# A change to a kernel

A Trainium2 kernel in Tile for eight cores. Each change is traced through the code before it is run; then its result is given, and at the end why.

## The inputs

From the reference program:

~~~python
D_MODEL = 1024
BATCH = 1
SEQ = 1024
DEPTH = 2
N_A = max(1, DEPTH // 2)
N_B = DEPTH - N_A
D_CONV = D_MODEL
CONV_K = 3
N_HEADS = 16
HEAD_DIM = D_MODEL // N_HEADS
D_ATTN = N_HEADS * HEAD_DIM
Q_BLOCK = 128
EPS = 1e-6
kernel_name = "yoco_shortconv_stickbreaking_adaln"
_drawn_inputs = setup_float32
def setup_float32(seed: int = 0) -> dict:
    key = jax.random.key(0)
    ks = jax.random.split(key, 20)
    D = D_MODEL
    nrm = lambda k, shape, s: jax.random.normal(k, shape, jnp.float32) * s
    return {
        "x": nrm(ks[0], (BATCH, SEQ, D), 1.0),
        "c": nrm(ks[1], (BATCH, D), 1.0),
        "a_mod_w": nrm(ks[2], (N_A, D, 3 * D), 0.02),
        "a_mod_b": nrm(ks[3], (N_A, 3 * D), 0.01),
        "a_norm_g": 1.0 + nrm(ks[4], (N_A, D), 0.02),
        "a_w_in": nrm(ks[5], (N_A, D, 4 * D_CONV), D ** -0.5),
        "a_conv_w": nrm(ks[6], (N_A, CONV_K, D_CONV), CONV_K ** -0.5),
        "a_w_out": nrm(ks[7], (N_A, D_CONV, D), D_CONV ** -0.5),
        "kv_mod_w": nrm(ks[8], (D, 2 * D), 0.02),
        "kv_mod_b": nrm(ks[9], (2 * D,), 0.01),
        "kv_norm_g": 1.0 + nrm(ks[10], (D,), 0.02),
        "w_kv": nrm(ks[11], (D, 2 * D_ATTN), D ** -0.5),
        "b_mod_w": nrm(ks[12], (N_B, D, 3 * D), 0.02),
        "b_mod_b": nrm(ks[13], (N_B, 3 * D), 0.01),
        "b_norm_g": 1.0 + nrm(ks[14], (N_B, D), 0.02),
        "b_w_qz": nrm(ks[15], (N_B, D, 2 * D_ATTN), D ** -0.5),
        "b_w_out": nrm(ks[16], (N_B, D_ATTN, D), D_ATTN ** -0.5),
        "final_norm_g": 1.0 + nrm(ks[17], (D,), 0.02),
    }
def setup_float32(seed=0):
    import zlib
    import numpy as np
    out = dict(_drawn_inputs(seed))
    spreads = {}
    factors = {'a_mod_b': 3.91,
     'a_norm_g': 3.72,
     'kv_mod_b': 8.0,
     'kv_norm_g': 8.0,
     'b_mod_b': 8.0,
     'b_norm_g': 8.0,
     'final_norm_g': 2.885}
    for name, (base, spread) in spreads.items():
        noise = np.random.default_rng([zlib.crc32(name.encode()), seed]).standard_normal(out[name].shape)
        drawn = base * np.exp(spread * noise) if base else spread * noise
        out[name] = __import__('jax').numpy.asarray(drawn.astype(out[name].dtype))
    for name, factor in factors.items():
        out[name] = (out[name] * factor).astype(out[name].dtype)
    return out
def setup_inputs():
    return {k: jnp.asarray(v).astype(jnp.bfloat16) for k, v in setup_float32(0).items()}
~~~

## The kernel

This version passes the check below. Parts that the changes do not touch are left out, as marked.

~~~python
from concourse import mybir, bass
AF = mybir.ActivationFunctionType
OP = mybir.AluOpType
AX = mybir.AxisListType
bf = mybir.dt.bfloat16
f16 = mybir.dt.float16
f32 = mybir.dt.float32
RG = [list(range(8))]
EPS = 1e-6
def input_shard_spec():
    ax = ("core_a", "core_b", "hbm")
    return {
# ... lines 13 to 19 left out
def kernel(tc, ins, outs):
    nc = tc.nc
    ins = {k: t[tuple(slice(None) for _ in t.shape)] for k, t in ins.items()}
    PS = bass.MemoryType.PSUM
    with (
        tc.tile_pool(name="sb", bufs=1) as sb,
        tc.tile_pool(name="wk", bufs=2) as wk,
        tc.tile_pool(name="pbig", bufs=2, space=PS) as pbig,
        tc.tile_pool(name="pt", bufs=2, space=PS) as pt,
        tc.tile_pool(name="pm", bufs=1, space=PS) as pmm,
        tc.manual_schedule(),
    ):
# ... lines 32 to 34 left out
        def bulk(dst, src, depth=3):
            d = nc.sync.dma_start(out=dst, in_=src)
            if len(queue) >= depth:
                tc.add_manual_dep(
                    d.ins, queue[-depth].ins.name,
                    mybir.DependencyInfo(mybir.DependencyClass.Sync, mybir.DependencyReason.DATA),
                    reason="bounds the transfers in flight",
                )
            queue.append(d)
            return d
# ... lines 45 to 48 left out
        warm0 = sb.tile([1, 1], f32, name="warm0")
        nc.vector.memset(warm0[:], 0.0)
# ... lines 51 to 53 left out
        nc.scalar.activation(warm0[:], warm0[:], AF.Silu)
        vecs = sb.tile([16, 128], bf, name="vecs")
        vecs2 = sb.tile([16, 128], bf, name="vecs2")
        nc.scalar.dma_start(out=vecs[0:8, :], in_=rows8(ins["c"][0]))
        bmoda = sb.tile([1, 384], bf, name="bmoda")
        nc.scalar.dma_start(out=bmoda[:], in_=ins["a_mod_b"])
        nc.scalar.dma_start(out=vecs[8:16, :], in_=rows8(ins["a_norm_g"][0]))
        wam = sb.tile([128, 8, 384], bf, name="wam", tag="s6")
        amw = kxn(ins["a_mod_w"][0])
        for k0, k1 in ((0, 3), (3, 6), (6, 8)):
            bulk(wam[:, k0:k1], amw[:, k0:k1])
        pid = nc.sync.partition_id()
        hh = (pid >> 2).with_bounds(min_val=0, max_val=1)
        g4 = (pid & 3).with_bounds(min_val=0, max_val=3)
        xtt = sb.tile([128, 4, 1024], bf, name="xtt", tag="s8x")
        xh = sb.tile([4, 1024], bf, name="xh")
        def load_x(s, j):
            bulk(xtt[:, 2 * s + j, :], x[bass.ds(hh * 256 + (512 * s + 128 * j), 128), :])
        wins = [sb.tile([128, 8, 2, 256], bf, name=f"win{i}", tag=("s8a", "s8b")[i]) for i in range(2)]
        winv = ins["a_w_in"][0].rearrange("(a p) (g c) -> p a g c", p=128, g=4)
        def load_win(i, j):
            src = (2, 1, 3, 0)[2 * i + j]
            for k0 in (0, 4):
                bulk(wins[i][:, k0:k0 + 4, j], winv[:, k0:k0 + 4, src, bass.ds(g4 * 256, 256)])
        load_x(0, 0)
        load_x(0, 1)
        load_win(0, 0)
        load_win(0, 1)
        load_x(1, 0)
        load_x(1, 1)
        nc.sync.dma_start(out=xh[0:2, :], in_=x[bass.ds(hh * 254, 2), :])
        nc.sync.dma_start(out=xh[2:4, :], in_=x[bass.ds(hh * 256 + 510, 2), :])
        cwr = sb.tile([3, 256], bf, name="cwr")
        nc.sync.dma_start(out=cwr[:], in_=ins["a_conv_w"][0][:, bass.ds(g4 * 256, 256)])
        load_win(1, 0)
        load_win(1, 1)
        wkm = sb.tile([128, 8, 640], bf, name="wkm")
        kmw = kxn(ins["kv_mod_w"])
        bmw = kxn(ins["b_mod_w"][0])
        nc.sync.dma_start(out=vecs2[0:8, :], in_=rows8(ins["kv_norm_g"]))
        nc.sync.dma_start(out=vecs2[8:16, :], in_=rows8(ins["b_norm_g"][0]))
# ... lines 95 to 104 stand in the diff
        wao = sb.tile([128, 8, 1024], bf, name="wao", tag="s16")
        aow = kxn(ins["a_w_out"][0])
        for o in range(4):
            for k0 in (0, 4):
                bulk(wao[:, k0:k0 + 4, o * 256:(o + 1) * 256], aow[:, k0:k0 + 4, o * 256:(o + 1) * 256])
# ... lines 110 to 118 stand in the diff
            nc.sync.dma_start(
                out=gfin[c * 32:(c + 1) * 32, :],
                in_=ins["final_norm_g"][c * 256:(c + 1) * 256].unsqueeze(0).broadcast_to([32, 256]),
            )
        ident = sb.tile([128, 128], bf, name="ident")
        nc.gpsimd.memset(ident[:], 0.0)
        nc.gpsimd.affine_select(
            out=ident[:], in_=ident[:], compare_op=OP.not_equal, fill=1.0, base=0,
            pattern=[[-1, 128]], channel_multiplier=1,
        )
        identh = sb.tile([128, 128], f16, name="identh")
        nc.gpsimd.tensor_copy(identh[:], ident[:])
        mneg = sb.tile([128, 128], bf, name="mneg")
        nc.gpsimd.memset(mneg[:], 0.0)
        nc.gpsimd.affine_select(
            out=mneg[:], in_=mneg[:], compare_op=OP.is_ge, fill=-1e30, base=-1,
            pattern=[[-1, 128]], channel_multiplier=1,
        )
        mhalf = sb.tile([128, 1], f32, name="mhalf")
        nc.gpsimd.memset(mhalf[:], -0.5)
        ones = sb.tile([128, 128], f32, name="ones")
        nc.gpsimd.memset(ones[:], 1.0)
        onesq = sb.tile([128, 128], bf, name="onesq")
        nc.gpsimd.memset(onesq[:], 1.0)
        onesb = sb.tile([128, 2], bf, name="onesb")
        nc.gpsimd.memset(onesb[:, 0:1], 1.0)
        nc.gpsimd.memset(onesb[:, 1:2], 0.0)
        zero1 = sb.tile([128, 1], f32, name="zero1")
        nc.gpsimd.memset(zero1[:], 0.0)
        quad = sb.tile([128, 4, 32], f32, name="quad")
        nc.gpsimd.tensor_tensor(quad[:, 0], ident[:, 0:32], ident[:, 32:64], OP.add)
        nc.gpsimd.tensor_tensor(quad[:, 1], ident[:, 64:96], ident[:, 96:128], OP.add)
        nc.gpsimd.tensor_tensor(quad[:, 0], quad[:, 0], quad[:, 1], OP.add)
        for c in range(1, 4):
            nc.gpsimd.tensor_copy(quad[:, c], quad[:, 0])
        def keep_warm(n):
            ps = pmm.tile([128, 512], f32, name="mm")
            for _ in range(n):
                nc.tensor.matmul(ps[:], ident[:], idle[:], start=True, stop=True)
        flags = sb.tile([128, 8], f32, name="flags")
        nc.gpsimd.memset(flags[:, 0:4], 0.0)
        nc.gpsimd.memset(flags[:, 4:8], 1.0)
        def rstd_of(ssq, n, name):
            ms = wk.tile([n, 1], f32, name=f"ms{name}")
            nc.vector.tensor_scalar(ms[:], ssq, 1.0 / 1024, EPS, op0=OP.mult, op1=OP.add)
            r = wk.tile([n, 1], f32, name=f"r{name}")
            nc.gpsimd.tensor_tensor(r[:], ms[:], mhalf[0:n, :], OP.pow)
            return r
        def hilo(src, shape, name):
            hl = sb.tile([*shape, 2], bf, name=name)
            nc.vector.tensor_copy(hl[..., 0], src)
            nc.vector.tensor_tensor(hl[..., 1], src, hl[..., 0], OP.subtract)
            return hl
        def interleave(*gens):
            gens = list(gens)
            while gens:
                gens = [g for g in gens if next(g, g) is not g]
        def opened(dsts):
            cm = tc.collective(replica_groups=RG, shared_outs=dsts, sems=len(dsts))
            cc = cm.__enter__()
            left = [len(dsts)]
            def sender(k):
                def send(src, **pattern):
                    inc = cc.remote_dma_broadcast_einops(dsts[k], src, remote_sem=cc.sems[k], **pattern)
                    cc.wait_inc(cc.sems[k], inc, acquire=[dsts[k]])
                    left[0] -= 1
                    if not left[0]:
                        cm.__exit__(None, None, None)
                return send
            return [sender(k) for k in range(len(dsts))]
# ... lines 189 to 196 stand in the diff
        SCATTER = dict(rearrange="R p S f -> S p R f")
        vc = sb.tile([128, 38], f32, name="vc")
        fl = sb.tile([128, 1], f32, name="fl")
        nc.vector.tensor_copy(fl[:], flags[:, bass.ds(vid, 1)])
        keep_warm(5)
        pv = pt.tile([128, 64], bf, name="t")
        nc.tensor.transpose(pv[:, 0:8], vecs[0:8, :], ident[0:8, 0:8])
        sc = sb.tile([128, 8], f32, name="sc")
        nc.scalar.activation(sc[:], pv[:, 0:8], AF.Silu)
        sc2 = hilo(sc[:], [128, 8], "sc2")
        keep_warm(3)
        def modulate(w, nblk, bias, name, send):
            ps = pt.tile([128, nblk, 2], f32, name="t")
            for j in range(nblk):
                for k in range(8):
                    nc.tensor.matmul(ps[:, j, :], w[:, k, j * 128:(j + 1) * 128], sc2[:, k, :], start=(k == 0), stop=False)
                nc.tensor.matmul(
                    ps[:, j, :], bias[0:1, j * 128:(j + 1) * 128], onesb[0:1, :], start=False, stop=True
                )
            m = sb.tile([128, nblk], f32, name=name)
            nc.vector.tensor_reduce(m[:], ps[:], axis=AX.X, op=OP.add)
            send(m[:], **GATHER)
        modulate(wam, 3, bmoda, "moda", send_mod1)
        moda = modall[0][:].rearrange("p r j -> p (r j)")
        gsa = sb.tile([128, 8], f32, name="gsa")
        sha = moda[:, 0:8]
        gatea = moda[:, 16:24]
        hT = sb.tile([128, 8, 516], bf, name="hT", tag="s8h")
        def normed(rows, n):
            junk = wk.tile([n, 1024], bf, name="junk")
            ssq = wk.tile([n, 1], f32, name="ssqx")
            nc.scalar.activation(junk[:], rows, AF.Square, accum_out=ssq[:])
            r = wk.tile([n, 1], f32, name="rx")
            nc.gpsimd.tensor_scalar(r[:], ssq[:], 1024 * EPS, None, op0=OP.add)
            nc.gpsimd.tensor_tensor(r[:], r[:], mhalf[0:n, :], OP.pow)
            xn = wk.tile([n, 1024], bf, name="xn")
            nc.vector.tensor_scalar(xn[:], rows, r[:], 32.0, op0=OP.mult, op1=OP.mult)
            return xn
        def modulated(dst, src, k):
            if k < 4:
                nc.scalar.activation(dst, src, AF.Identity, scale=gsa[:, k:k + 1], bias=sha[:, k:k + 1])
            else:
                nc.vector.tensor_scalar(dst, src, gsa[:, k:k + 1], sha[:, k:k + 1], op0=OP.mult, op1=OP.add)
        def transposed_x(p, xn):
# ... lines 241 to 252 stand in the diff
                            ps[:, j, cb * 256:cb * 256 + 256], wins[i][:, k, j, cb * 128:cb * 128 + 128],
                            hT[:, k, 4 + s * 256:260 + s * 256], start=(n == 0), stop=(n == 7),
                        )
        def halo():
            ph = pmm.tile([128, 2, 2, 4], f32, name="po")
            for j in range(2):
                for cb in range(2):
                    for k in range(8):
                        nc.tensor.matmul(
                            ph[:, j, cb, :], wins[0][:, k, j, cb * 128:cb * 128 + 128], hT[:, k, 0:4],
                            start=(k == 0), stop=(k == 7),
                        )
            uh = sb.tile([128, 2, 4], f32, name="uh")
            nc.vector.tensor_copy(uh[:], ph[:, 0])
            ch = sb.tile([128, 2, 4], f32, name="ch")
# ... lines 268 to 282 stand in the diff
            nc.scalar.copy(u[:], p1[:, 0])
            nc.vector.tensor_tensor(
                cu[:, s, :, 2:258], p1[:, 1].rearrange("p (a b) -> p a b", a=2), u[:].rearrange("p (a b) -> p a b", a=2), OP.mult
            )
        def silu_z(p2):
            sz = wk.tile([128, 512], f32, name="sz")
            nc.scalar.activation(sz[:], p2[:, 0], AF.Silu)
            return sz
        last_y = [None]
        def send_y(s, p2, csz, send):
            y = wk.tile([128, 8, 2, 32], bf, name="y", tag="k1")
            last_y[0] = nc.vector.tensor_tensor(
                y[:], p2[:, 1].rearrange("p (c S t) -> p S c t", c=2, S=8), csz[:].rearrange("p (c S t) -> p S c t", c=2, S=8), OP.mult
            )
            send(y[:].rearrange("p r c t -> p r (c t)"), **SCATTER)
        def out_a(px, s, half):
            yr = yrs[s]
            for o in range(4):
                for k in range(8):
                    nc.tensor.matmul(
                        px[:, o, :], wao[:, k, (half * 4 + o) * 128:(half * 4 + o + 1) * 128],
                        yr[:].rearrange("p (a g) c t -> p g c a t", a=2)[:, k // 2, k % 2], start=(k == 0), stop=(k == 7)
                    )
        sqs = [sb.tile([128, 8, 64], bf, name=f"sq{s}") for s in range(2)]
        def residual(px, s, half):
            o = slice(half * 4, half * 4 + 4)
            x1 = x1T[s]
            for j in range(4):
                k = half * 4 + j
                nc.vector.scalar_tensor_tensor(
                    x1[:, k], px[:, j], gatea[:, k:k + 1], xoT[:, k, s * 64:(s + 1) * 64], OP.mult, OP.add
                )
            nc.scalar.activation(sqs[s][:, o], x1[:, o], AF.Square)
        def rstd_1(s):
            pss = pbig.tile([64, 1], f32, name="big")
            for k in range(8):
                nc.tensor.matmul(pss[:], sqs[s][:, k, :], onesb[:, 0:1], start=(k == 0), stop=(k == 7))
            return rstd_of(pss[:], 64, "1")
        def spread(r):
            dg = wk.tile([64, 64], f32, name="dg")
            nc.vector.tensor_scalar(dg[:], ident[0:64, 0:64], r[:], None, op0=OP.mult)
            prb = pbig.tile([128, 64], f32, name="big")
            nc.tensor.matmul(prb[:], ones[0:64, :], dg[:], start=True, stop=True)
            return prb
        last_xn1 = [None]
        def send_x(s, prb, send):
            xn1 = wk.tile([128, 8, 64], bf, name="xn1", tag="k1")
            last_xn1[0] = nc.vector.tensor_tensor(xn1[:], x1T[s][:], prb[:].unsqueeze(1).broadcast_to([128, 8, 64]), OP.mult)
            send(xn1[:].rearrange("p k t -> p (k t)"), **GATHER)
        keep_warm(5)
        p0a = pt.tile([128, 4, 256], bf, name="t")
        p0b = pt.tile([128, 4, 256], bf, name="t")
        xn0 = normed(xtt[:, 0, :], 128)
        xn1 = normed(xtt[:, 1, :], 128)
        pv2 = pmm.tile([128, 64], bf, name="po")
        nc.tensor.transpose(pv2[:, 0:16], vecs[0:16, :], ident[0:16, 0:16])
        nc.vector.tensor_copy(vc[:, 8:16], pv2[:, 8:16])
        for j, xn in ((0, xn0), (1, xn1)):
            for k in (4, 0, 5, 1, 6, 2, 7, 3):
                p = p0a if k < 4 else p0b
                nc.tensor.transpose(p[:, k % 4, j * 128:j * 128 + 128], xn[:, k * 128:(k + 1) * 128], ident[:])
        keep_warm(3)
        nc.vector.scalar_tensor_tensor(gsa[:], moda[:, 8:16], 1.0, vc[:, 8:16], OP.add, OP.mult)
        for k in range(8):
            modulated(hT[:, k, 4:260], (p0a if k < 4 else p0b)[:, k % 4, :], k)
        xn2 = normed(xtt[:, 2, :], 128)
        xn3 = normed(xtt[:, 3, :], 128)
        xnh = normed(xh[:], 4)
        p1 = pbig.tile([128, 2, 512], f32, name="big")
        proj_a(p1, 0, (0, 1), 0)
        gated_c(0, p1)
        p2 = pt.tile([128, 8, 128], bf, name="t")
        transposed_x(p2, xn2)
        p3 = pt.tile([128, 8, 128], bf, name="t")
        transposed_x(p3, xn3)
        ph = pmm.tile([128, 8, 4], bf, name="po")
        for k in range(8):
            nc.tensor.transpose(ph[:, k, :], xnh[:, k * 128:(k + 1) * 128], ident[0:4, 0:4])
        hh1 = sb.tile([128, 8, 4], f32, name="hh1")
        nc.vector.tensor_tensor(hh1[:], ph[:], gsa[:].unsqueeze(2).broadcast_to([128, 8, 4]), OP.mult)
        nc.vector.tensor_tensor(hT[:, :, 0:4], hh1[:], sha.unsqueeze(2).broadcast_to([128, 8, 4]), OP.add)
        pv3 = pmm.tile([128, 64], bf, name="mm")
        for cb in range(2):
            nc.tensor.transpose(pv3[:, cb * 4:cb * 4 + 3], cwr[:, cb * 128:(cb + 1) * 128], ident[0:3, 0:3])
        nc.vector.tensor_copy(vc[:, 32:38].rearrange("p (j c) -> p c j", c=2), pv3[:, 0:8].rearrange("p (c j) -> p c j", c=2)[:, :, 0:3])
        pz = pbig.tile([128, 2, 512], f32, name="big")
        proj_a(pz, 1, (0,), 0)
        for j, p in ((0, p2), (1, p3)):
            for k in range(8):
                dst, src = hT[:, k, 260 + 128 * j:388 + 128 * j], p[:, k, :]
                if j == 0:
# ... lines 374 to 398 stand in the diff
        nc.scalar.copy(xoT[:], po[:])
# ... lines 400 to 413 stand in the diff
                scale = (gsb if g < 2 else gsk)[:, k:k + 1]
                if eng is nc.scalar:
# ... lines 416 to 425 stand in the diff
                tc.add_manual_dep(
                    d.ins, after.ins.name,
                    mybir.DependencyInfo(mybir.DependencyClass.Sync, mybir.DependencyReason.DATA),
# ... lines 429 to 473 stand in the diff
                if nfold[0] < 16:
                    k, c = nfold[0] // 2, nfold[0] % 2
# ... lines 476 to 483 stand in the diff
        nc.gpsimd.memset(vT[:, 0:1], 0.0)
        dvT = sb.tile([128, 1024], f16, name="dvT")
        dv = sb.tile([128, 8, 128], f16, name="dv")
        zs = sb.tile([128, 1024], f32, name="zs")
        ps_z, sgz = {}, {}
        def project(ps, h, g):
            cols = slice(h * 512, h * 512 + 512)
            for k in range(8):
                if k == 4:
                    yield
                rhs = xall[h][:, :, k, :].rearrange("p r (a t) -> p a r t", a=2)
                nc.tensor.matmul(ps[:], wpf[:, g, k, :], rhs, start=(k == 0), stop=(k == 7))
            bias = b2[:, g:g + 1]
            if g == 0:
                nc.scalar.activation(qT[:, cols], ps[:], AF.Identity, bias=bias)
            elif g == 2:
                nc.scalar.activation(kT[:, cols], ps[:], AF.Identity, bias=bias)
            elif g == 3:
                c0 = h * 512
                nc.scalar.activation(vT[:, c0 + 1:c0 + 513], ps[:], AF.Identity, bias=bias)
            else:
                ps_z[h], sgz[h] = ps, wk.tile([128, 512], f32, name="sgz", tag="u")
                nc.scalar.activation(sgz[h][:], ps[:], AF.Sigmoid, bias=bias)
        def turn_v(h):
            c0 = h * 512
            p = pt.tile([128, 4, 128], f16, name="t")
            for j in range(4):
                nc.tensor.transpose(p[:, j, :], dvT[:, c0 + j * 128:c0 + (j + 1) * 128], identh[:])
            nc.scalar.copy(dv[:, h * 4:h * 4 + 4, :], p[:])
        sbuf = [sb.tile([128, 2, 1024], f32, name=f"sbuf{i}", tag=("s8a", "s8b")[i]) for i in range(2)]
        Pt = sb.tile([128, 3, 2, 1024], f16, name="Pt", tag="s8x")
        aTb = sb.tile([128, 2, 2, 8, 128], f16, name="aTb", tag="s8h")
        falls = sb.tile([128, 4, 8, 256], bf, name="falls", tag="s16")
        gTs = [sb.tile([128, 8, 32], bf, name=f"gT{h}") for h in range(4)]
        grs = [sb.tile([128, 8, 32], bf, name=f"gr{h}") for h in range(4)]
        ORDER = (3, 2, 5, 4, 7, 6, 1, 0)
        def weigh(i):
            u = ORDER.index(i)
            n = 128 * (i + 1)
            zt = [pbig.tile([128, 1024], f32, name="big") for _ in range(2)]
            for c0 in range(0, n, 512):
# ... lines 525 to 527 left out
                    rows = slice(e * 64, e * 64 + 64)
                    nc.tensor.matmul(zt[e][:, c0:c1], qT[rows, i * 128:(i + 1) * 128], kT[rows, c0:c1], start=True, stop=not last)
                if last:
                    for e in range(2):
                        nc.tensor.matmul(zt[e][:, n - 128:n], ident[:], mneg[:], start=False, stop=True)
            for e in range(2):
                nc.scalar.activation(sbuf[u % 2][:, e, 0:n], zt[e][:, 0:n], AF.Sigmoid, scale=-0.125)
        def stick(i, e):
            u = ORDER.index(i)
            n = 128 * (i + 1)
            P, s = Pt[:, u % 3, e, 0:n], sbuf[u % 2][:, e, 0:n]
            nc.vector.tensor_tensor_scan(P[:, ::-1], s[:, ::-1], zero1[:].broadcast_to([128, n]), 1.0, OP.mult, OP.add)
            nc.gpsimd.affine_select(
                out=P[:, n - 128:n], in_=P[:, n - 128:n], compare_op=OP.is_ge, fill=0.0, base=-1,
                pattern=[[-1, 128]], channel_multiplier=1,
            )
        def turn(i):
            u = ORDER.index(i)
            for e in range(2):
                P = Pt[:, u % 3, e, :]
                p = pt.tile([128, 8, 128], f16, name="t")
                for j in range(i + 1):
                    nc.tensor.transpose(p[:, j, :], P[:, j * 128:(j + 1) * 128], identh[:])
                nc.scalar.copy(aTb[:, u % 2, e, 0:i + 1, :], p[:, 0:i + 1, :])
        def apply(i):
            u = ORDER.index(i)
            po = pmm.tile([128, 128], f32, name="po")
            nc.tensor.matmul(po[:], identh[:], vT[:, i * 128:(i + 1) * 128], start=True, stop=False)
            for j in range(i + 1):
                for e in range(2):
                    rows = slice(e * 64, e * 64 + 64)
                    nc.tensor.matmul(po[rows, :], dv[:, j, rows], aTb[:, u % 2, e, j, :], start=False, stop=(j == i))
            pos[i] = po
        pos = {}
        def gate(i):
            po = pos.pop(i)
            S0 = (i % 2) * 4
            nc.vector.tensor_tensor(
# ... lines 566 to 572 stand in the diff
            fall = falls[:, n]
            ps = (pbig if slot == "big" else pmm).tile([128, 256], f32, name=slot)
            for k in range(8):
                for c in range(4):
                    nc.tensor.matmul(
                        ps[c * 32:c * 32 + 32, :], gr[:, k, :], wbo[:, k, c * 256:c * 256 + 256], start=(k == 0), stop=False,
                        tile_position=(0, c * 32),
                    )
            for j in range(2):
                for q in range(2):
                    for c in range(4):
                        nc.tensor.matmul(
                            ps[c * 32:c * 32 + 32, j * 128:(j + 1) * 128], x1hl[s][:, c * 2 + j, a * 32:a * 32 + 32, q], ident[:],
                            start=False, stop=(j == 1 and q == 1), tile_position=(0, c * 32),
                        )
            junk = wk.tile([128, 256], bf, name="junk2", tag="junk")
            ssq = wk.tile([128, 1], f32, name="ssqf")
            nc.scalar.activation(junk[:], ps[:], AF.Square, accum_out=ssq[:])
            yield
            pss = pt.tile([128, 1], f32, name="t")
            nc.tensor.matmul(pss[:], quad[:].rearrange("p a b -> p (a b)"), ssq[:], start=True, stop=True)
            r = rstd_of(pss[:], 128, "f")
            yield
            fin = wk.tile([128, 256], bf, name="fin")
            nc.vector.scalar_tensor_tensor(fin[:], ps[:], r[:], gfin[:], OP.mult, OP.mult)
            senders[4 + n](fin[:], **GATHER)
            ov = out.rearrange("(n r t) f -> n t r f", n=4, r=8)
            for c in range(4):
                (nc.scalar if n == 0 and c % 2 else nc.sync).dma_start(
# ... lines 602 to 607 stand in the diff
                key = arg[0:2]
# ... lines 609 to 614 stand in the diff
            elif op == "S":
                nc.vector.scalar_tensor_tensor(zs[:, i * 512:i * 512 + 512], ps_z[i][:], b2[:, 1:2], sgz[i][:], OP.add, OP.mult)
            elif op == "V":
                turn_v(i)
            elif op == "Z":
                weigh(i)
            elif op == "C":
                stick(i, int(arg[1]))
            elif op == "T":
                turn(i)
            elif op == "A":
                apply(i)
            elif op == "g":
                gate(i)
            elif op == "X":
                senders[i](gTs[i][:], **SCATTER)
            elif op == "F":
                if i not in parts:
                    parts[i] = finish(i, arg[2:])
                next(parts[i], None)
            elif op == "K":
# ... lines 636 to 645 stand in the diff
~~~

## The check

Each version is built for the chip and then run in the instruction-level simulator with its race detector on. The run must end, and the outputs must be finite and agree with the reference within bounds. A version can fail by a data race, a semaphore race, a deadlock, NaN or inf, wrong values, a read of memory that it has not written, or a refusal by the build. The simulator fills memory that was never written with NaN and refuses most reads of bytes that still belong to an earlier tile. Tile gives a tile its slot at its first write; tiles of one tag take their slots in the order in which the code first writes them, while other ready work may be reordered; a deadlock over slots is found when the kernel is built. The race detector takes semaphore waits and drains, with what follows from them, as order. Queue order serves between TensorE's matmuls and transposes, except in the row-tile case below; on another engine it does not order a compute instruction's write after an earlier compute instruction's read, whatever the distance. It also counts as data races, when nothing orders them, two engines on one PSUM bank and 32-partition quadrant, reads included; two matmuls from different row tiles of one tiling mode into one bank and quadrant; and two Pool instructions in which different Q7 cores both read or both write the same 16 partitions, the cores being counted from each operand's start partition. A wait on an engine's compute instruction covers its earlier compute instructions. Most reads of SBUF or PSUM bytes last written under another tensor's name are refused, padding included.

## Change 1, to the kernel above

~~~diff
--- before.py
+++ after.py
@@ -95,10 +95,6 @@
         bmodb = sb.tile([1, 640], bf, name="bmodb")
         nc.sync.dma_start(out=bmodb[:, 0:256], in_=ins["kv_mod_b"].unsqueeze(0))
         nc.sync.dma_start(out=bmodb[:, 256:640], in_=ins["b_mod_b"])
-        for k0 in (0, 4):
-            bulk(wkm[:, k0:k0 + 4, 0:256], kmw[:, k0:k0 + 4])
-        for k0, k1 in ((0, 3), (3, 6), (6, 8)):
-            bulk(wkm[:, k0:k1, 256:640], bmw[:, k0:k1])
         xo = sb.tile([128, 1024], bf, name="xo")
         for s in range(4):
             nc.sync.dma_start(out=xo[32 * s:32 * s + 32, :], in_=x[bass.ds(pid * 32 + 256 * s, 32), :])
@@ -110,9 +106,14 @@
         wp = sb.tile([128, 8, 4, 128], bf, name="wp")
         wqv = ins["b_w_qz"][0].rearrange("(a p) (g c) -> p a g c", p=128, g=2)
         wkv = ins["w_kv"].rearrange("(a p) (g c) -> p a g c", p=128, g=2)
+        for k0 in (0, 4):
+            bulk(wkm[:, k0:k0 + 4, 0:256], kmw[:, k0:k0 + 4])
+        for k0, k1 in ((0, 3), (3, 6), (6, 8)):
+            bulk(wkm[:, k0:k1, 256:640], bmw[:, k0:k1])
         for g in (2, 0, 3, 1):
             v = wqv[:, :, g] if g < 2 else wkv[:, :, g - 2]
-            bulk(wp[:, :, g], v[:, :, bass.ds(pid * 128, 128)])
+            for k0 in (0, 4):
+                bulk(wp[:, k0:k0 + 4, g], v[:, k0:k0 + 4, bass.ds(pid * 128, 128)])
         wbo = sb.tile([128, 8, 1024], bf, name="wbo")
         gfin = sb.tile([128, 256], bf, name="gfin")
         for c in range(4):
@@ -189,8 +190,8 @@
         yrs = [sb.tile([128, 8, 2, 32], bf, name=f"yr{h}") for h in range(2)]
         xall = [sb.tile([128, 8, 8, 64], bf, name=f"xall{h}") for h in range(2)]
         modall = [sb.tile([128, 8, n], f32, name=f"modall{n}") for n in (3, 5)]
-        send_mod1, send_y0, send_mod2, send_y1, send_x0, send_x1 = opened(
-            [modall[0][:], yrs[0][:].rearrange("p r c t -> p r (c t)"), modall[1][:], yrs[1][:].rearrange("p r c t -> p r (c t)")]
+        send_mod1, send_mod2, send_y0, send_y1, send_x0, send_x1 = opened(
+            [t[:] for t in modall] + [t[:].rearrange("p r c t -> p r (c t)") for t in yrs]
             + [t[:].rearrange("p r k t -> p r (k t)") for t in xall]
         )
         GATHER = dict(repeat="R p f -> S p R f")
@@ -241,12 +242,11 @@
             for k in range(8):
                 nc.tensor.transpose(p[:, k], xn[:, k * 128:(k + 1) * 128], ident[:])
         xoT = sb.tile([128, 8, 128], bf, name="xoT")
-        cwd = sb.tile([128, 6, 128], bf, name="cwd")
         cu = sb.tile([128, 2, 2, 258], bf, name="cu")
         x1T = [sb.tile([128, 8, 64], f32, name=f"x1T{h}") for h in range(2)]
         x1hl = []
-        def proj_a(ps, i, js, s):
-            for cb in range(2):
+        def proj_a(ps, i, js, s, cbs=(0, 1)):
+            for cb in cbs:
                 for n, k in enumerate((4, 0, 5, 1, 6, 2, 7, 3)):
                     for j in js:
                         nc.tensor.matmul(
@@ -268,15 +268,17 @@
             nc.vector.tensor_tensor(ch[:], ph[:, 1], uh[:], OP.mult)
             nc.vector.tensor_scalar(cu[:, 0, :, 0:2], ch[:, :, 0:2], fl[:], None, op0=OP.mult)
             nc.vector.tensor_copy(cu[:, 1, :, 0:2], ch[:, :, 2:4])
-        def conv(s, sz):
-            pc = pmm.tile([128, 512], f32, name=("mm", "po")[s])
+        cvs = [sb.tile([128, 2, 256], f32, name=f"cv{s}") for s in range(2)]
+        def conv(s, j):
             for cb in range(2):
-                for j in range(3):
-                    nc.tensor.matmul(
-                        pc[:, cb * 256:cb * 256 + 256], cwd[:, 2 * j + cb], cu[:, s, cb, j:j + 256], start=(j == 0), stop=(j == 2)
-                    )
+                w, src, acc = vc[:, 32 + 2 * j + cb:33 + 2 * j + cb], cu[:, s, cb, j:j + 256], cvs[s][:, cb]
+                if j == 2:
+                    nc.vector.tensor_scalar(acc, src, w, None, op0=OP.mult)
+                else:
+                    nc.vector.scalar_tensor_tensor(acc, src, w, acc, OP.mult, OP.add)
+        def gated_z(s, sz):
             csz = wk.tile([128, 512], f32, name="csz")
-            nc.vector.tensor_tensor(csz[:], pc[:], sz[:], OP.mult)
+            nc.vector.tensor_tensor(csz[:], cvs[s][:].rearrange("p a b -> p (a b)"), sz[:], OP.mult)
             return csz
         def gated_c(s, p1):
             u = wk.tile([128, 512], f32, name="u")
@@ -374,25 +376,16 @@
                     nc.scalar.activation(dst, src, AF.Identity, scale=gsa[:, k:k + 1], bias=sha[:, k:k + 1])
                 else:
                     nc.vector.tensor_scalar(dst, src, gsa[:, k:k + 1], sha[:, k:k + 1], op0=OP.mult, op1=OP.add)
-        for j in range(6):
-            nc.vector.tensor_scalar(cwd[:, j], ident[:], vc[:, 32 + j:33 + j], None, op0=OP.mult)
         sz0 = silu_z(pz)
+        conv(0, 2)
         halo()
+        conv(0, 1)
+        conv(0, 0)
         proj_a(pz, 1, (1,), 0)
-        csz = conv(0, sz0)
+        csz = gated_z(0, sz0)
         send_y(0, pz, csz, send_y0)
         p1 = pbig.tile([128, 2, 512], f32, name="big")
-        proj_a(p1, 0, (0, 1), 1)
-        gated_c(1, p1)
-        modulate(wkm, 5, bmodb, "mod2", send_mod2)
-        mod2 = modall[1]
-        mkv = sb.tile([128, 16], f32, name="mkv")
-        mb = sb.tile([128, 24], f32, name="mb")
-        gsk = sb.tile([128, 8], f32, name="gsk")
-        gsb = sb.tile([128, 8], f32, name="gsb")
-        pz = pbig.tile([128, 2, 512], f32, name="big")
-        proj_a(pz, 1, (0,), 1)
-        sz1 = silu_z(pz)
+        proj_a(p1, 0, (0, 1), 1, (0,))
         po = pt.tile([128, 8, 128], bf, name="t")
         for k in range(8):
             nc.tensor.transpose(po[:, k, :], xo[:, k * 128:(k + 1) * 128], ident[:])
@@ -400,14 +393,35 @@
         pv4 = pt.tile([128, 64], bf, name="t")
         nc.tensor.transpose(pv4[:, 0:16], vecs2[:], ident[0:16, 0:16])
         nc.vector.tensor_copy(vc[:, 16:32], pv4[:, 0:16])
-        csz = conv(1, sz1)
-        proj_a(pz, 1, (1,), 1)
+        px0 = [pmm.tile([128, 4, 64], f32, name=n) for n in ("mm", "po")]
+        out_a(px0[0], 0, 0)
+        residual(px0[0], 0, 0)
+        out_a(px0[1], 0, 1)
+        residual(px0[1], 0, 1)
+        proj_a(p1, 0, (0, 1), 1, (1,))
+        gated_c(1, p1)
+        r0 = rstd_1(0)
+        conv(1, 2)
+        modulate(wkm, 5, bmodb, "mod2", send_mod2)
+        prb0 = spread(r0)
+        send_x(0, prb0, send_x0)
+        conv(1, 1)
+        conv(1, 0)
+        pz = pbig.tile([128, 2, 512], f32, name="big")
+        proj_a(pz, 1, (0,), 1)
+        sz1 = silu_z(pz)
+        nc.scalar.activation(warm0[:], warm0[:], AF.Sigmoid)
+        csz = gated_z(1, sz1)
+        mod2 = modall[1]
+        mkv = sb.tile([128, 16], f32, name="mkv")
+        mb = sb.tile([128, 24], f32, name="mb")
+        gsk = sb.tile([128, 8], f32, name="gsk")
+        gsb = sb.tile([128, 8], f32, name="gsb")
         nc.vector.tensor_copy(mkv[:].rearrange("p (r j) -> p r j", j=2), mod2[:, :, 0:2])
         nc.vector.tensor_copy(mb[:].rearrange("p (r j) -> p r j", j=3), mod2[:, :, 2:5])
         nc.vector.scalar_tensor_tensor(gsk[:], mkv[:, 8:16], 1.0, vc[:, 16:24], OP.add, OP.mult)
         nc.vector.scalar_tensor_tensor(gsb[:], mb[:, 8:16], 1.0, vc[:, 24:32], OP.add, OP.mult)
-        send_y(1, pz, csz, send_y1)
-        nc.scalar.activation(warm0[:], warm0[:], AF.Sigmoid)
+        proj_a(pz, 1, (1,), 1)
         wpf = sb.tile([128, 4, 8, 128], bf, name="wpf")
         def fold_p(eng, g, k0, k1):
             for k in range(k0, k1):
@@ -416,10 +430,19 @@
                     eng.mul(wpf[:, g, k], wp[:, k, g], scale)
                 else:
                     eng.tensor_scalar(wpf[:, g, k], wp[:, k, g], scale, None, op0=OP.mult)
+        fold_p(nc.scalar, 2, 0, 4)
+        fold_p(nc.vector, 2, 4, 6)
+        send_y(1, pz, csz, send_y1)
+        fold_p(nc.vector, 2, 6, 8)
+        shk = hilo(mkv[:, 0:8], [128, 8], "shk")
+        shb = hilo(mb[:, 0:8], [128, 8], "shb")
+        fold_p(nc.scalar, 0, 0, 4)
+        fold_p(nc.vector, 0, 4, 8)
         dgk = sb.tile([128, 8, 128], bf, name="dgk")
         for k in range(8):
-            nc.gpsimd.tensor_scalar(dgk[:, k], ident[:], mb[:, 16 + k:17 + k], None, op0=OP.mult)
+            nc.vector.tensor_scalar(dgk[:, k], ident[:], mb[:, 16 + k:17 + k], None, op0=OP.mult)
         grow = sb.tile([128, 1024], bf, name="grow")
+        b2 = sb.tile([128, 4], f32, name="b2")
         def load_wbo(k0, k1, after):
             for k in range(k0, k1):
                 d = nc.sync.dma_start(out=wbo[:, k], in_=ins["b_w_out"][0][k * 128:(k + 1) * 128, :])
@@ -429,45 +452,18 @@
                     reason="keeps the exchange first",
                 )
         load_wbo(0, 4, last_y[0])
-        px = [[pmm.tile([128, 4, 64], f32, name=n) for n in ("mm", "po")], [pt.tile([128, 4, 64], f32, name="t") for _ in range(2)]]
-        out_a(px[0][0], 0, 0)
-        residual(px[0][0], 0, 0)
-        fold_p(nc.scalar, 2, 0, 6)
-        out_a(px[0][1], 0, 1)
-        residual(px[0][1], 0, 1)
-        keep_warm(1)
-        r0 = rstd_1(0)
-        shk = hilo(mkv[:, 0:8], [128, 8], "shk")
-        shb = hilo(mb[:, 0:8], [128, 8], "shb")
-        fold_p(nc.scalar, 2, 6, 8)
-        fold_p(nc.scalar, 0, 0, 5)
-        out_a(px[1][0], 1, 0)
-        prb0 = spread(r0)
-        out_a(px[1][1], 1, 1)
-        send_x(0, prb0, send_x0)
-        residual(px[1][0], 1, 0)
-        residual(px[1][1], 1, 1)
-        pg = pbig.tile([128, 8, 128], f32, name="big")
-        for k in range(8):
-            nc.tensor.matmul(pg[:, k, :], onesq[:], dgk[:, k], start=True, stop=True)
-        r1 = rstd_1(1)
-        nc.scalar.copy(grow[:, 0:512], pg[:, 0:4].rearrange("p a b -> p (a b)"))
-        nc.scalar.copy(grow[:, 512:1024], pg[:, 4:8].rearrange("p a b -> p (a b)"))
-        fold_p(nc.vector, 0, 5, 7)
-        prb1 = spread(r1)
-        pb2 = pbig.tile([128, 4, 2], f32, name="big")
-        b2 = sb.tile([128, 4], f32, name="b2")
-        for g in (2, 0, 3, 1):
+        def shifted(gs):
+            pb2 = pbig.tile([128, 4, 2], f32, name="big")
+            for g in gs:
+                for k in range(8):
+                    nc.tensor.matmul(pb2[:, g, :], wp[:, k, g, :], (shb if g < 2 else shk)[:, k, :], start=(k == 0), stop=(k == 7))
+                nc.vector.tensor_reduce(b2[:, g:g + 1], pb2[:, g:g + 1, :], axis=AX.X, op=OP.add)
+        def gate_rows():
+            pg = pbig.tile([128, 8, 128], f32, name="big")
             for k in range(8):
-                nc.tensor.matmul(pb2[:, g, :], wp[:, k, g, :], (shb if g < 2 else shk)[:, k, :], start=(k == 0), stop=(k == 7))
-        send_x(1, prb1, send_x1)
-        load_wbo(4, 8, last_xn1[0])
-        nc.vector.tensor_reduce(b2[:], pb2[:], axis=AX.X, op=OP.add)
-        fold_p(nc.vector, 0, 7, 8)
-        fold_p(nc.scalar, 3, 0, 4)
-        fold_p(nc.vector, 3, 4, 8)
-        fold_p(nc.vector, 1, 0, 8)
-        keep_warm(2)
+                nc.tensor.matmul(pg[:, k, :], onesq[:], dgk[:, k], start=True, stop=True)
+            nc.scalar.copy(grow[:, 0:512], pg[:, 0:4].rearrange("p a b -> p (a b)"))
+            nc.scalar.copy(grow[:, 512:1024], pg[:, 4:8].rearrange("p a b -> p (a b)"))
         nfold = [0]
         def fold(eng, n):
             for _ in range(n):
@@ -476,8 +472,6 @@
                     nfold[0] += 1
                     w = wbo[:, k, c * 512:(c + 1) * 512]
                     eng.tensor_tensor(w, w, grow[:, c * 512:(c + 1) * 512], OP.mult)
-        for s in range(2):
-            x1hl.append(hilo(x1T[s][:], [128, 8, 64], f"x1hl{s}"))
         qkv = sb.tile([128, 2, 1024], bf, name="qkv")
         qT, kT = qkv[:, 0, :], qkv[:, 1, :]
         vT = sb.tile([128, 1025], f16, name="vT")
@@ -566,7 +560,7 @@
                 gTs[i // 2][:, S0:S0 + 4, :], po[:].rearrange("p (S t) -> p S t", t=32),
                 zs[:, i * 128:(i + 1) * 128].rearrange("p (S t) -> p S t", t=32), OP.mult,
             )
-        senders = opened([g[:] for g in grs] + [falls[:, n] for n in range(4)])
+        senders = []
         def finish(n, slot):
             s, a = n // 2, n % 2
             gr = grs[n]
@@ -602,6 +596,7 @@
                     out=ov[n, :, :, c * 256:(c + 1) * 256], in_=fall[c * 32:c * 32 + 32],
                 )
         parts = {}
+        px1 = []
         def step(op, arg):
             i = int(arg[0]) if arg else 0
             if op == "P":
@@ -609,6 +604,25 @@
                 if key not in parts:
                     parts[key] = project(pmm.tile([128, 512], f32, name=arg[3:]), i, int(arg[1]))
                 next(parts[key], None)
+            elif op == "B":
+                shifted([int(c) for c in arg])
+            elif op == "w":
+                fold_p(nc.scalar if arg[3] == "a" else nc.vector, i, int(arg[1]), int(arg[2]))
+            elif op == "O":
+                if i == 0:
+                    px1[:] = [pt.tile([128, 4, 64], f32, name="t") for _ in range(2)]
+                out_a(px1[i], 1, i)
+                residual(px1[i], 1, i)
+            elif op == "R":
+                px1.append(rstd_1(1))
+            elif op == "Q":
+                send_x(1, spread(px1.pop()), send_x1)
+                load_wbo(4, 8, last_xn1[0])
+                senders.extend(opened([g[:] for g in grs] + [falls[:, n] for n in range(4)]))
+            elif op == "h":
+                x1hl.append(hilo(x1T[i][:], [128, 8, 64], f"x1hl{i}"))
+            elif op == "E":
+                gate_rows()
             elif op == "D":
                 c0 = i * 512
                 nc.vector.tensor_tensor(dvT[:, c0:c0 + 512], vT[:, c0:c0 + 512], vT[:, c0 + 1:c0 + 513], OP.subtract)
@@ -636,10 +650,10 @@
                 keep_warm(i)
             elif op == "G":
                 fold(nc.gpsimd, 1)
-        plan = """P02amm P00apo G P02bmm P00bpo P12amm G G G Z3 G G C31 G P12bmm G C30 P10apo Z2 G P10bpo P03amm Z5
-            P03bmm C20 C21 C50 P13apo C51 D0 T2 Z4 P01amm T3 P13bpo G V0 C41 P01bmm C40 D1 Z7 A3 S0 g3 G G T5
-            P11amm A2 C70 Z6 G V1 g2 C71 P11bmm T4 X1 A5 G G Z1 S1 T7 g5 C60 A4 C61 g4 G F10mm X2 T6 C11 C10 A7
-            F11mm g7 F12mm Z0 C00 T1 A6 g6 F20big C01 A1 T0 X3 g1 A0 g0 X0 F21big F30mm F00big F22big F31mm
-            F01big F32mm F02big"""
+        plan = """B20 P02amm P02bmm O0 O1 P00apo R P00bpo h0 w304d w348a Q P03amm E P03bmm w108d P01apo P01bpo B31 Z3
+            C31 C30 Z2 D0 V0 S0 G G C20 T3 C21 h1 K2 P12amm P12bmm A3 P10amm T2 g3 P10bmm Z5 A2 C50 g2 C51
+            P13amm P13bmm  X1 Z4 D1 V1 P11amm P11bmm C41 T5 C40 S1 Z7 A5 C70 g5 G G G Z6 C71 T4 A4 G G Z1 g4 T7
+            X2 C60 C61 A7 G G G G G G G F10mm T6 C11 C10 F11mm g7 F12mm Z0 C00 T1 A6 g6 F20big C01 A1 T0 X3 g1
+            A0 g0 X0 F21big F30mm F00big F22big F31mm F01big F32mm F02big"""
         for st in plan.split():
             step(st[0], st[1:])
~~~

### Trace

1. The diff, hunk by hunk.
 - Loads: the `wkm` transfers move behind `wao`; each `wp` load becomes two of four k rows.
 - Collective: the list becomes both `modall`, both `yrs`, both `xall`, with names reordered.
 - `cwd` is dropped; `proj_a` gains `cbs`.
 - `conv` becomes VectorE work into `cvs` (2 tiles of [128,2,256] f32), with `gated_z` after it.
 - Main sequence: `conv` is split around `halo`; `px0` uses tags "mm" and "po"; the work of half 0 moves before `modulate(wkm...)`.
 - Folds: `fold_p` calls move; `dgk` moves to VectorE; `b2` is declared earlier.
 - `shifted` and `gate_rows` become functions; `x1hl` and the second `opened` move into steps.
 - `step` gains B, w, O, R, Q, h, E; the plan is rewritten.

2. Loads. Does a moved transfer lose its writer before a reader? `wkm` is still written whole: columns 0:256 for k 0:4 and 4:8, and 256:640 for k 0:3, 3:6, 6:8. Its reader, `modulate(wkm, 5, ...)`, comes later. `wp` gets k 0:4 and 4:8 for each g, which is all eight. Each manual dependency points back to an earlier queue entry. Closed.

3. Collective. Names and indices: `send_mod1` to `modall[0]`, `send_mod2` to `modall[1]`, `send_y0` and `send_y1` to `yrs[0]` and `yrs[1]`, then `xall`. They match. Sends are issued as mod1, y0, mod2, x0, y1, x1, each on its own `cc.sems[k]`. The sixth one, in step Q, brings `left[0]` to 0 before `senders.extend(opened(...))`. Nothing indexes `senders` before Q; X1 is the first use.

4. The convolution. `vc[:, 32:38]` is laid out "(j c)", so column `32 + 2 * j + cb` is the right tap. First trip, `conv(0, 2)`: it reads `cu[:, 0, cb, 2:258]`, written by `gated_c(0, p1)`, and writes `cvs[0][:, cb]` whole. `halo` then writes `cu[:, 0, :, 0:2]` and `cu[:, 1, :, 0:2]`; `conv(0, 1)` reads 1:257 and `conv(0, 0)` reads 0:256, both afterwards. Last trips: `conv(1, 2)` follows `gated_c(1, p1)`, and 1 and 0 follow that. Is the in-place accumulation legal? Two SBUF tensors and a [128,1] scalar all start at partition 0, and input and output coincide element for element. The Trainium skill (VectorE page) says a same-engine read-after-write needs a semaphore; Tile supplies those. Closed.

5. PSUM slots in the main sequence. Tag "big" has two slots: the second `p1` takes the first `p1`'s slot, released by `gated_c(0)`; `pss` of `rstd_1(0)` takes that of `pz`, released by `send_y(0, ...)`; `prb0` and the next `pz` follow `gated_c(1, p1)` and the reader of `pss`. `px0` takes "mm" and "po" after `pv3` and `halo` are read. `proj_a(p1, 0, (0, 1), 1, (0,))` completes the cb=0 columns before `(1,)` starts; `first_mm` clears bits and not data, so the finished half stays. No cycle appears.

6. Folds before the plan. `wpf` g=2: scalar 0:4, vector 4:6 and 6:8. g=0: scalar 0:4, vector 4:8. Both are complete. In the plan, `w304d` and `w348a` fill g=3, and `w108d` fills g=1, each before P03 or P01. `shk` and `shb` are made before step B. Closed for `wpf`.

7. `b2`. Who writes each column before it is read? Previously `nc.vector.tensor_reduce(b2[:], pb2[:], ...)` wrote all four before the plan. Now only `shifted` writes: `nc.vector.tensor_reduce(b2[:, g:g+1], pb2[:, g:g+1, :], ...)`. Plan order by hand:
 - B20: arg "20", gs = [2, 0], so columns 2 and 0 are written.
 - P02amm, P02bmm: `bias = b2[:, 2:3]`, written. P00apo, P00bpo: column 0, written.
 - P03amm: h=0, g=3, first four k, then the yield.
 - P03bmm: the remaining k, then `nc.scalar.activation(vT[:, c0 + 1:c0 + 513], ps[:], AF.Identity, bias=bias)` with `b2[:, 3:4]`.
 - P01bpo: `AF.Sigmoid` with `b2[:, 1:2]`.
 - B31: only here are columns 3 and 1 written.

8. Can anything make those columns good at P03bmm? `b2` is an `sb` tile with a tag of its own and bufs=1; no memset touches it, and no other printed line writes it. Could the order change? The step loop emits the read before the write, so tracked dependencies make B31's write wait for the read, as a write after a read. P03 thus reads bytes nobody wrote, on every schedule; the simulator holds NaN there. `vT` columns 1:513 would take it, then `dvT`, `dv`, `apply`, and the outputs. P01 does the same to `sgz[0]`.

9. The other steps, briefly. O0 creates both `px1` tiles in tag "t", whose two slots are free after `po`, `pv4` and the `modulate` tile. R appends to `px1` and Q pops it, so the list indices hold. `P01apo` keeps "po" until S0, ahead of A3; `P11amm` keeps "mm" until S1, ahead of F10mm. `h0` and `h1` append in order before F00 and F20 use `x1hl`. E writes `grow` before the first G.

10. G count. `fold(nc.gpsimd, 1)` advances `nfold` by one and needs 16 for k=0..7, c=0..1. The old plan has 1+3+2+1+1+1+1+2+1+2+1 = 16. The new one has 2 (after S0), 3 (after g5), 2 (after A4) and 7 (after A7), 14 in all. Indices 14 and 15 (k=7, c=0 and 1) are never scaled by `grow`, so `wbo[:, 7]` stays without its gate. By itself that would give finite wrong values.

11. Weighing. The read of `b2[:, 3:4]` at P03bmm is certain on every schedule and comes long before the output product that the missing folds spoil. Nothing earlier was found to refuse or hang. The forecast is a read of never-written memory, with the NaN that follows as its symptom and the missing folds behind it.

Verdict before the run: it reads memory that it has not written, or goes out of bounds (chance of passing: 3 in 100).

### Result

The version read memory that it had not written, or went out of bounds.

~~~text
concourse.bass_interp.WorkerFailure: Worker process crashed during simulation: 1 (exit code 1), 2 (exit code 1), 3 (exit code 1), 4 (exit code 1), 5 (exit code 1), 6 (exit code 1), 7 (exit code 1), 8 (exit code 1)
Worker 1 raised RuntimeError: Attempt to read data for sbuf tensor b2_831 (id: 100) accessed memory that's uninitialized
(The other workers' errors are in this exception's `raised`, and on stderr.)
~~~

## Trying a fix

Steps 7 and 8 found this: the uninitialized `b2_831` is `b2`, whose column 3 P03bmm reads before B31 writes it; column 1 is equally early at P01bpo. B31 must precede both. Step 10's shortage, 14 G against 16, is mended too.

~~~diff
--- before.py
+++ after.py
@@ -651,7 +651,7 @@
             elif op == "G":
                 fold(nc.gpsimd, 1)
-        plan = """B20 P02amm P02bmm O0 O1 P00apo R P00bpo h0 w304d w348a Q P03amm E P03bmm w108d P01apo P01bpo B31 Z3
+        plan = """B20 P02amm P02bmm O0 O1 P00apo R P00bpo h0 w304d w348a Q P03amm E B31 P03bmm w108d P01apo P01bpo Z3
             C31 C30 Z2 D0 V0 S0 G G C20 T3 C21 h1 K2 P12amm P12bmm A3 P10amm T2 g3 P10bmm Z5 A2 C50 g2 C51
-            P13amm P13bmm  X1 Z4 D1 V1 P11amm P11bmm C41 T5 C40 S1 Z7 A5 C70 g5 G G G Z6 C71 T4 A4 G G Z1 g4 T7
+            P13amm P13bmm G G X1 Z4 D1 V1 P11amm P11bmm C41 T5 C40 S1 Z7 A5 C70 g5 G G G Z6 C71 T4 A4 G G Z1 g4 T7
             X2 C60 C61 A7 G G G G G G G F10mm T6 C11 C10 F11mm g7 F12mm Z0 C00 T1 A6 g6 F20big C01 A1 T0 X3 g1
             A0 g0 X0 F21big F30mm F00big F22big F31mm F01big F32mm F02big"""
~~~

B31 now writes columns 3 and 1 before either bias is read; `wp`, `shk` and `shb` already exist. Its "big" tile can follow `prb` or `pg`, whose readers precede it, so no slot cycle appears. The folds total 2+2+3+2+7 = 16 before F10mm. The remaining risk is a second fault hidden in the changed collectives or the early exchange, since the first run stopped before the later plan. Chance of passing: 85 in 100.

The patched version passed the check.

The pass confirms that `b2` columns 3 and 1 now exist before their readers; the patched version was not run on a chip. It cures the fault and keeps the change. The 16 matmuls of `B31` now stand ahead of `P03bmm`, which gives up the later place that the plan gave them. No run tested the two added folds alone, so only the count of 16 supports them; the run of folds before `F10mm` could also take them.

## Why change 1 failed

The deciding rule is the check's: most reads of bytes never written are refused, an activation's bias as here among them. Before the change, one `nc.vector.tensor_reduce(b2[:], pb2[:], ...)` filled all four columns before the plan began. Tile keeps the order in which the steps emit a read and a later write, so it cannot supply a value that comes too late.

On a chip (not run) the activation would add leftover SBUF bytes as the bias of `vT`, and `P01bpo` would do likewise for `sgz[0]`, so a chip would be harmed too.

The trace in hindsight. Steps 7 and 8 decided it, by walking the plan from `B20` to `B31` and finding no other writer of `b2`. Step 11's "with the NaN that follows as its symptom" is false, and step 8's chain from `vT` columns 1:513 to the outputs, and to `sgz[0]`, fails with it as a forecast of this run. The simulator refused the read itself, so the run ended there and no NaN travelled on. The message confirms the tensor; the instruction is named only by the code.

Step 1 is also loose where it moves the work of half 0 before `modulate(wkm...)`: `spread(r0)` and `send_x(0, prb0, send_x0)` come after it, which does not touch the verdict.

Step 10 recounts correctly. That second fault is real by the code, but no run showed it: the first stopped at the read, and the patched version has 2 + 2 + 3 + 2 + 7 = 16 folds, so it lacks it.

To carry over. When one whole-tile write is split into per-column writes driven by a schedule string, walk the string and check that each column's writing step precedes its first reading step. Recount repeated steps against the total their counter needs.
